# Second-tile router logits, PSUM written-bit preparation and residual seeding of the four sum banks between the output projection and the first expert pair

A Trainium2 kernel in raw Bass, reviewed for correctness before it was run.

## The reference

~~~python
import math
import jax, jax.numpy as jnp
from jax import lax
import numpy as np
D_MODEL = 1024
BATCH = 1
SEQ = 256
DEPTH = 1
EPS = 1e-5
NEG_INF = -1e30
A_HEADS = 8
A_HEAD_DIM = 64
A_WIDTH = A_HEADS * A_HEAD_DIM
A_PATTERNS = ((128, 1), (512, 4), (2048, 16))
A_QBLOCK = 64
B_HEADS = 8
B_NOPE = 64
B_ROPE = 32
B_V = 64
B_WIDTH = B_HEADS * B_V
Q_LORA = 256
KV_LORA = 128
ROPE_THETA = 10000.0
B_QBLOCK = 128
OFF_QA = 0
OFF_KA = OFF_QA + A_WIDTH
OFF_VA = OFF_KA + A_WIDTH
OFF_CQ = OFF_VA + A_WIDTH
OFF_CKV = OFF_CQ + Q_LORA
OFF_KR = OFF_CKV + KV_LORA
OFF_GA = OFF_KR + B_ROPE
OFF_GB = OFF_GA + D_MODEL
IN_COLS = OFF_GB + D_MODEL
N_EXPERTS = 32
TOP_K = 4
D_EXPERT = D_MODEL
SWIGLU_LIMIT = 7.0
SWIGLU_ALPHA = 1.702
MOE_BLOCK = 256
kernel_name = "hybrid_dilated_mla_moe_encoder"
def rmsnorm(x, g):
    xf = x.astype(jnp.float32)
    y = xf * lax.rsqrt(jnp.mean(xf * xf, axis=-1, keepdims=True) + EPS)
    return (y * g.astype(jnp.float32)).astype(x.dtype)
def alibi_slopes(n_heads):
    return 2.0 ** (-8.0 * (jnp.arange(n_heads, dtype=jnp.float32) + 1.0) / n_heads)
def dilated_pattern(q, k, v, window, dilation, slopes):
    B, S, H, Dh = q.shape
    hw = window // (2 * dilation)
    L = S // dilation
    nb = -(-L // A_QBLOCK)
    Lp = nb * A_QBLOCK
    W = A_QBLOCK + 2 * hw
    def strided(t):
        return t.reshape(B, L, dilation, H, Dh).transpose(0, 2, 1, 3, 4)
    qs = jnp.pad(strided(q), ((0, 0), (0, 0), (0, Lp - L), (0, 0), (0, 0)))
    kpad = ((0, 0), (0, 0), (hw, Lp - L + hw), (0, 0), (0, 0))
    ks = jnp.pad(strided(k), kpad)
    vs = jnp.pad(strided(v), kpad)
    qb = qs.reshape(B, dilation, nb, A_QBLOCK, H, Dh)
    kidx = jnp.arange(nb)[:, None] * A_QBLOCK + jnp.arange(W)[None, :]
    kb = ks[:, :, kidx]
    vb = vs[:, :, kidx]
    qpos = jnp.arange(nb)[:, None] * A_QBLOCK + jnp.arange(A_QBLOCK)[None, :]
    kpos = kidx - hw
    rel = kpos[:, None, :] - qpos[:, :, None]
    valid = (jnp.abs(rel) <= hw) & (kpos[:, None, :] >= 0) & (kpos[:, None, :] < L)
    dist = (jnp.abs(rel) * dilation).astype(jnp.float32)
    bias = -slopes[None, :, None, None] * dist[:, None, :, :]
    s = jnp.einsum('bdnqhe,bdnkhe->bdnhqk', qb, kb).astype(jnp.float32) * (A_HEAD_DIM ** -0.5)
    s = jnp.where(valid[:, None], s + bias, NEG_INF)
    m = jnp.max(s, axis=-1, keepdims=True)
    p = jnp.exp(s - m)
    l = jnp.sum(p, axis=-1)
    o = jnp.einsum('bdnhqk,bdnkhe->bdnqhe', (p / l[..., None]).astype(v.dtype), vb).astype(jnp.float32)
    lse = m[..., 0] + jnp.log(l)
    o = o.reshape(B, dilation, Lp, H, Dh)[:, :, :L].transpose(0, 2, 1, 3, 4).reshape(B, S, H, Dh)
    lse = lse.transpose(0, 1, 2, 4, 3).reshape(B, dilation, Lp, H)[:, :, :L]
    lse = lse.transpose(0, 2, 1, 3).reshape(B, S, H)
    return o, lse
def dilated_mixture(q, k, v):
    slopes = alibi_slopes(A_HEADS)
    outs, lses = [], []
    for window, dilation in A_PATTERNS:
        o, lse = dilated_pattern(q, k, v, window, dilation, slopes)
        outs.append(o)
        lses.append(lse)
    w = jax.nn.softmax(jnp.stack(lses, axis=0), axis=0)
    o = jnp.sum(w[..., None] * jnp.stack(outs, axis=0), axis=0)
    B, S = q.shape[0], q.shape[1]
    return o.reshape(B, S, A_WIDTH).astype(q.dtype)
def rope(x, cos, sin):
    xf = x.astype(jnp.float32)
    half = xf.shape[-1] // 2
    x1, x2 = xf[..., :half], xf[..., half:]
    return jnp.concatenate([x1 * cos - x2 * sin, x2 * cos + x1 * sin], axis=-1).astype(x.dtype)
def mla(c_q_raw, c_kv_raw, k_rope_raw, g_q, g_kv, w_uq, w_uk, w_uv):
    B, S, _ = c_q_raw.shape
    c_q = rmsnorm(c_q_raw, g_q)
    q = jnp.einsum('bsr,rhe->bshe', c_q, w_uq)
    q_nope, q_rope = q[..., :B_NOPE], q[..., B_NOPE:]
    c_kv = rmsnorm(c_kv_raw, g_kv)
    k_nope = jnp.einsum('bsr,rhe->bshe', c_kv, w_uk)
    v = jnp.einsum('bsr,rhe->bshe', c_kv, w_uv)
    pos = jnp.arange(S, dtype=jnp.float32)
    inv_freq = ROPE_THETA ** (-jnp.arange(0, B_ROPE, 2, dtype=jnp.float32) / B_ROPE)
    ang = pos[:, None] * inv_freq[None, :]
    cos, sin = jnp.cos(ang), jnp.sin(ang)
    q_rope = rope(q_rope, cos[None, :, None], sin[None, :, None])
    k_rope = rope(k_rope_raw, cos[None], sin[None])
    scale = (B_NOPE + B_ROPE) ** -0.5
    nb = S // B_QBLOCK
    qn = q_nope.reshape(B, nb, B_QBLOCK, B_HEADS, B_NOPE).transpose(1, 0, 2, 3, 4)
    qr = q_rope.reshape(B, nb, B_QBLOCK, B_HEADS, B_ROPE).transpose(1, 0, 2, 3, 4)
    def attend(blk):
        qn_b, qr_b = blk
        s = (jnp.einsum('bqhe,bkhe->bhqk', qn_b, k_nope)
             + jnp.einsum('bqhe,bke->bhqk', qr_b, k_rope)).astype(jnp.float32) * scale
        p = jax.nn.softmax(s, axis=-1)
        return jnp.einsum('bhqk,bkhe->bqhe', p.astype(v.dtype), v)
    o = lax.map(attend, (qn, qr))
    return o.transpose(1, 0, 2, 3, 4).reshape(B, S, B_WIDTH)
def moe(h, w_router, b_router, w_gu, b_gu, w_down, b_down):
    B, S, D = h.shape
    T = B * S
    xt = h.reshape(T, D)
    logits = (xt @ w_router + b_router).astype(jnp.float32)
    top_v, top_i = lax.top_k(logits, TOP_K)
    gates = jax.nn.softmax(top_v, axis=-1)
    N = T * TOP_K
    e_flat = top_i.reshape(N).astype(jnp.int32)
    tok_flat = (jnp.arange(N, dtype=jnp.int32) // TOP_K).astype(jnp.int32)
    g_flat = gates.reshape(N)
    order = jnp.argsort(e_flat)
    e_sorted = e_flat[order]
    counts = jnp.bincount(e_flat, length=N_EXPERTS).astype(jnp.int32)
    padded = (counts + MOE_BLOCK - 1) // MOE_BLOCK * MOE_BLOCK
    start = jnp.cumsum(counts) - counts
    pend = jnp.cumsum(padded)
    pstart = pend - padded
    rank = jnp.arange(N, dtype=jnp.int32) - start[e_sorted]
    dest = pstart[e_sorted] + rank
    NP = N + N_EXPERTS * MOE_BLOCK
    row_tok = jnp.full((NP,), T, dtype=jnp.int32).at[dest].set(tok_flat[order])
    row_w = jnp.zeros((NP,), jnp.float32).at[dest].set(g_flat[order])
    nblk = NP // MOE_BLOCK
    blk_start = jnp.arange(nblk, dtype=jnp.int32) * MOE_BLOCK
    blk_e = jnp.minimum(jnp.sum(pend[None, :] <= blk_start[:, None], axis=1), N_EXPERTS - 1).astype(jnp.int32)
    x_pad = jnp.concatenate([xt, jnp.zeros((1, D), xt.dtype)], axis=0)
    xb = x_pad[row_tok].reshape(nblk, MOE_BLOCK, D)
    def expert_block(args):
        xblk, e = args
        gu = xblk @ w_gu[e] + b_gu[e]
        gate = jnp.minimum(gu[:, :D_EXPERT], SWIGLU_LIMIT)
        up = jnp.clip(gu[:, D_EXPERT:], -SWIGLU_LIMIT, SWIGLU_LIMIT)
        act = (up + 1.0) * (gate * jax.nn.sigmoid(SWIGLU_ALPHA * gate))
        return act @ w_down[e] + b_down[e]
    yb = lax.map(expert_block, (xb, blk_e)).reshape(NP, D)
    out = jnp.zeros((T + 1, D), jnp.float32).at[row_tok].add(row_w[:, None] * yb.astype(jnp.float32))
    return out[:T].reshape(B, S, D).astype(h.dtype)
def setup_inputs(seed: int = 0) -> dict:
    key = jax.random.key(seed)
    ks = jax.random.split(key, 20)
    n = jax.random.normal
    f = jnp.float32
    return {
        "x": n(ks[0], (BATCH, SEQ, D_MODEL), f),
        "norm1_g": 1.0 + 0.02 * n(ks[1], (DEPTH, D_MODEL), f),
        "w_in": n(ks[2], (DEPTH, D_MODEL, IN_COLS), f) * D_MODEL ** -0.5,
        "q_a_norm_g": 1.0 + 0.02 * n(ks[3], (DEPTH, Q_LORA), f),
        "kv_a_norm_g": 1.0 + 0.02 * n(ks[4], (DEPTH, KV_LORA), f),
        "w_uq": n(ks[5], (DEPTH, Q_LORA, B_HEADS, B_NOPE + B_ROPE), f) * Q_LORA ** -0.5,
        "w_uk": n(ks[6], (DEPTH, KV_LORA, B_HEADS, B_NOPE), f) * KV_LORA ** -0.5,
        "w_uv": n(ks[7], (DEPTH, KV_LORA, B_HEADS, B_V), f) * KV_LORA ** -0.5,
        "w_a_out": n(ks[8], (DEPTH, A_WIDTH, D_MODEL), f) * A_WIDTH ** -0.5,
        "w_b_out": n(ks[9], (DEPTH, B_WIDTH, D_MODEL), f) * B_WIDTH ** -0.5,
        "w_o": n(ks[10], (DEPTH, D_MODEL, D_MODEL), f) * D_MODEL ** -0.5,
        "norm2_g": 1.0 + 0.02 * n(ks[11], (DEPTH, D_MODEL), f),
        "w_router": n(ks[12], (DEPTH, D_MODEL, N_EXPERTS), f) * D_MODEL ** -0.5,
        "b_router": 0.01 * n(ks[13], (DEPTH, N_EXPERTS), f),
        "w_gate_up": n(ks[14], (DEPTH, N_EXPERTS, D_MODEL, 2 * D_EXPERT), f) * D_MODEL ** -0.5,
        "b_gate_up": 0.02 * n(ks[15], (DEPTH, N_EXPERTS, 2 * D_EXPERT), f),
        "w_down": n(ks[16], (DEPTH, N_EXPERTS, D_EXPERT, D_MODEL), f) * D_EXPERT ** -0.5,
        "b_down": 0.02 * n(ks[17], (DEPTH, N_EXPERTS, D_MODEL), f),
        "final_g": 1.0 + 0.02 * n(ks[18], (D_MODEL,), f),
    }
def reference(x, norm1_g, w_in, q_a_norm_g, kv_a_norm_g, w_uq, w_uk, w_uv, w_a_out, w_b_out, w_o,
              norm2_g, w_router, b_router, w_gate_up, b_gate_up, w_down, b_down, final_g):
    B, S, D = x.shape
    for l in range(DEPTH):
        h = rmsnorm(x, norm1_g[l])
        z = h @ w_in[l]
        qa = z[..., OFF_QA:OFF_KA].reshape(B, S, A_HEADS, A_HEAD_DIM)
        ka = z[..., OFF_KA:OFF_VA].reshape(B, S, A_HEADS, A_HEAD_DIM)
        va = z[..., OFF_VA:OFF_CQ].reshape(B, S, A_HEADS, A_HEAD_DIM)
        o_a = dilated_mixture(qa, ka, va)
        o_b = mla(z[..., OFF_CQ:OFF_CKV], z[..., OFF_CKV:OFF_KR], z[..., OFF_KR:OFF_GA],
                  q_a_norm_g[l], kv_a_norm_g[l], w_uq[l], w_uk[l], w_uv[l])
        gate_a = jax.nn.sigmoid(z[..., OFF_GA:OFF_GB])
        gate_b = jax.nn.sigmoid(z[..., OFF_GB:IN_COLS])
        merged = gate_a * (o_a @ w_a_out[l]) + gate_b * (o_b @ w_b_out[l])
        x = x + merged @ w_o[l]
        h2 = rmsnorm(x, norm2_g[l])
        x = x + moe(h2, w_router[l], b_router[l], w_gate_up[l], b_gate_up[l], w_down[l], b_down[l])
    return rmsnorm(x, final_g)
_drawn_inputs = setup_inputs
def setup_inputs(seed=0):
    import zlib
    import numpy as np
    out = dict(_drawn_inputs(seed))
    spreads = {}
    factors = {'q_a_norm_g': 8.0,
     'kv_a_norm_g': 5.21,
     'b_gate_up': 5.153,
     'b_down': 24.136,
     'final_g': 24.584,
     'norm2_g': 3.252,
     'b_router': 4.075}
    for name, (base, spread) in spreads.items():
        noise = np.random.default_rng([zlib.crc32(name.encode()), seed]).standard_normal(out[name].shape)
        drawn = base * np.exp(spread * noise) if base else spread * noise
        out[name] = __import__('jax').numpy.asarray(drawn.astype(out[name].dtype))
    for name, factor in factors.items():
        out[name] = (out[name] * factor).astype(out[name].dtype)
    return out
~~~

## The kernel before

This version gave wrong values:

~~~text
output 0 (1, 256, 1024): relative error 3.028e-01 (under 2e-2 is asked for); farthest at (0, 151, 701): -58.18132019042969 for 12.036836624145508
~~~

Parts that the change does not touch are left out, as marked.

~~~python
import math
from contextlib import ExitStack
import numpy as np
import concourse.bass as bass
from concourse import mybir
F32 = mybir.dt.float32
I32 = mybir.dt.int32
ALU = mybir.AluOpType
ACT = mybir.ActivationFunctionType
AX_X = mybir.AxisListType.X
P = 128
D = 1024
SEQ = 256
TT = SEQ // P
KT = D // P
EPS = 1e-5
HEADS = 8
HD = 64
AW = HEADS * HD
NOPE, ROPE = 64, 32
QK_B = NOPE + ROPE
Q_RANK, KV_RANK = 256, 128
LATENT = Q_RANK + KV_RANK + ROPE
OFF_LATENT = 3 * AW
OFF_GATES = OFF_LATENT + LATENT
SCALE_A = HD ** -0.5
SCALE_B = QK_B ** -0.5
PATTERNS = ((128, 1), (512, 4), (2048, 16))
NEG = -1e30
BIG = 3e38
E = 32
TOP = 4
F = D
LIMIT, ALPHA = 7.0, 1.702
CAP = 64
ROUNDS = SEQ // CAP
BANK = 512
SLOT = 2048
RING = 24
LATE = 16
COLS = 20
FRONT = [("latent", 2), ("qk", 4), ("v", 2), ("uq", 1), ("uk", 1), ("uv", 1), ("gates", 8), ("out", 4), ("wo", 4)]
FIRST = {}
for _name, _n in FRONT:
    FIRST[_name] = sum(n for _, n in FRONT[:len(FIRST)])
N_FRONT = sum(n for _, n in FRONT)
UP_SLOTS = KT
DOWN_SLOTS = KT // 2
PER_EXPERT = UP_SLOTS + DOWN_SLOTS
PAIR = RING // PER_EXPERT
SPAN = 4
TURNS = E // PAIR
UNROLL = 2 * PAIR
def constants():
# ... lines 55 to 62 left out
    slots = np.tile(slot, (P, 1))
    before = (p[:, None] < p[None, :]).astype(np.float32)
    ones = np.ones((P, P))
    fold = np.tile(np.concatenate([np.eye(E), np.zeros((E, PAIR))], 1), (P // E, 1))
# ... lines 67 to 109 left out
def build(nc, x, x_cols, w_router, b_router, b_gate_up, b_down, final_g,
# ... lines 111 to 114 left out
    with ExitStack() as ctx:
        def sb(name, shape, dt=F32):
            return ctx.enter_context(nc.sbuf_tensor(name, shape, dt))
        def sem(name):
            return ctx.enter_context(nc.semaphore(name))
# ... lines 120 to 198 left out
        ps = ctx.enter_context(nc.psum_tensor("ps", [P, 8, BANK], F32))
        GATE, UP, Y, MIX, SUM = 0, 1, 2, 3, 4
# ... lines 201 to 266 left out
        def _(sp):
# ... lines 268 to 291 left out
            for n, (dst, src) in enumerate(front):
# ... lines 293 to 301 left out
                if n == FIRST["gates"] + 2:
                    sp.dma_start(router_w, w_router[0].rearrange("(k p) e -> p k e", p=P)).then_inc(s_mid, 16)
                    sp.dma_start(router_b, b_router[0:1, :].to_broadcast([P, E])).then_inc(s_mid, 16)
            def unit(i, g):
# ... lines 306 to 396 left out
            for t in range(TT):
                sp.wait_ge(fin_ready, t + 1)
                sp.dma_start(out_rows[:, t:t + 1, BANK:D], final[:, t:t + 1, BANK:D]).then_inc(s_out, 16)
            sp.wait_ge(s_out, 16 * 2 * TT)
        @block.gpsimd
        def _(pool):
# ... lines 403 to 428 left out
            pool.wait_ge(kr_ready, 1)
            turn(kr, kr_c, kr_b, False).then_inc(pool_step, 1)
            steps += 1
            pool.wait_ge(pool_step, steps)
# ... lines 433 to 441 left out
            pool.wait_ge(qb_ready, 2)
            turn(qb.rearrange("p t (h e) -> p t h e", h=HEADS)[:, :, :, NOPE:QK_B], rope_a, rope_b, True).then_inc(roped, 1)
            pool.wait_ge(pv_done, HEADS)
            pool.memset(y_e, 0.0).then_inc(cleared, 1)
            pool.memset(routing[:, :, :], 0.0).then_inc(moe_zero, 1)
            pool.memset(logits[:, :, E:E + TOP], BIG).then_inc(moe_zero, 1)
            pool.memset(strike[:, :, TOP:8], BIG).then_inc(moe_zero, 1)
            for n in range(2 * TT):
# ... lines 450 to 452 left out
                if n == TT - 1:
                    pool.wait_ge(logit_done, TT)
                    pool.memset(gated[:, 1], 0.0).then_inc(moe_zero, 1)
        @block.scalar
        def _(act):
            act.wait_ge(zeroed, 1)
            act.activation(warm[:, 0:1], eps[:, 0:1], ACT.Square)
            for t in range(TT):
                act.wait_ge(s_x[t], 16)
                act.activation(squared[:, t, 0:BANK], xrow[:, t, 0:BANK], ACT.Square, scale=D ** -0.5,
                               accum_out=sums[:, 12 + 2 * t:13 + 2 * t]).then_inc(squares, 1)
            for t in range(TT):
# ... lines 465 to 513 left out
                take_probsT(k)
                if k + 2 < 2 * HEADS:
                    exps(k + 2)
            for q in range(4):
                act.dma_start(up_bias[q * E:(q + 1) * E, :], b_gate_up[0][:, q * BANK:(q + 1) * BANK]).then_inc(s_bias, 16)
            act.wait_ge(freed, through("gates"))
            act.dma_start(x2, x_rows).then_inc(s_xagain, 16)
            act.wait_ge(cleared, 1)
            for n in range(2):
                act.dma_start(y_e[n * CAP:n * CAP + E, :], b_down[0][:, n * BANK:(n + 1) * BANK]).then_inc(down_bias_in, 16)
            for n in range(4):
                act.wait_ge(gz_ready, 8)
                act.activation(gateT[:, n:2 * KT:4, :], gateT[:, n:2 * KT:4, :], ACT.Sigmoid).then_inc(gates_on, 1)
            def x2_square(t, n):
                act.wait_ge(x2_ready, 2 * t + n + 1)
                act.activation(ps[:, SUM + 2 * t + n, :], x2[:, t, n * BANK:(n + 1) * BANK], ACT.Square, scale=D ** -0.5,
                               accum_out=sums[:, 4 + 2 * t + n:5 + 2 * t + n]).then_inc(x2_sq, 1)
            def last_square(part):
                act.wait_ge(x2_ready, 4 + part)
                act.wait_ge(x2_sq, 3)
                act.activation(ps[:, SUM + 2, part * SEQ:(part + 1) * SEQ], x2[:, 1, BANK + part * SEQ:BANK + (part + 1) * SEQ], ACT.Square,
                               scale=D ** -0.5, accum_out=sums[:, 7 + part:8 + part]).then_inc(x2_sq, 1)
            def open_sums(t, n, squared):
                act.wait_ge(x2_sq, squared)
                return act.activation(ps[:, SUM + 2 * t + n, :], x2[:, t, n * BANK:(n + 1) * BANK], ACT.Copy)
            x2_square(0, 0)
            x2_square(0, 1)
            act.wait_ge(x2T_ps, 2)
            act.activation(x2T[:, 4:8, :], ps[:, 1, :].rearrange("p (a b) -> p a b", a=4), ACT.Copy).then_inc(x2T_a, 1)
            open_sums(0, 0, 1)
            x2_square(1, 0)
            last_square(0)
            last_square(1)
            open_sums(0, 1, 5)
            open_sums(1, 0, 5)
            act.wait_ge(zeroed, 1)
            act.activation(warm[:, 0:1], eps[:, 0:1], ACT.Exp)
            for t in range(TT):
                act.wait_ge(top_ready, t + 1)
                last = act.activation(expo[:, t, :], logits[:, t, 0:E], ACT.Exp, bias=sums[:, 12 + t:13 + t])
            last.then_inc(expo_ready, 1)
            open_sums(1, 1, 5).then_inc(opened, 1)
            act.activation(warm[:, 1:2], eps[:, 0:1], ACT.Sigmoid)
            def take_gatedT(b, bank=MIX):
                return act.activation(gatedT[:, b].rearrange("p a b -> p (a b)"), ps[:, bank, 0:TT * P], ACT.Copy)
            act.wait_ge(first_ps, 1)
            take_gatedT(1, Y).then_inc(y_ready, 1)
            def first_pair():
                for u in range(PAIR):
                    act.wait_ge(gT_done, u + 1)
                    take_gatedT(u).then_inc(gT_ready, 1)
                    act.wait_ge(clamped, u + 1)
                    act.activation(sig, gate_c, ACT.Sigmoid, scale=ALPHA).then_inc(sig_ready, 1)
                act.wait_ge(freed, N_FRONT + PAIR * UP_SLOTS + DOWN_SLOTS)
                act.activation(y_e, ps[:, Y, :], ACT.Copy).then_inc(y_ready, 1)
                act.wait_ge(freed, N_FRONT + PAIR * PER_EXPERT)
                act.activation(y_e, ps[:, Y, :], ACT.Copy).then_inc(y_ready, 1)
            def final_square(t, n):
                act.wait_ge(*((first_banks, 2 * n + t + 1) if n + t < 2 else (scattered, 1)))
                return act.activation((x2 if n else final)[:, t, BANK:D], ps[:, SUM + 2 * t + n, :], ACT.Square, scale=D ** -0.5,
                                      accum_out=sums[:, 4 + 2 * t + n:5 + 2 * t + n]).then_inc(fin_sq, 1)
            def last_pair():
                for u in range(PAIR):
                    act.wait_ge(gT_done, E - PAIR + u + 1)
                    take_gatedT(u).then_inc(gT_ready, 1)
                    act.wait_ge(clamped, E - PAIR + u + 1)
                    act.activation(sig, gate_c, ACT.Sigmoid, scale=ALPHA).then_inc(sig_ready, 1)
                act.wait_ge(freed, N_FRONT + E * PER_EXPERT - DOWN_SLOTS)
# ... lines 582 to 587 left out
                act.wait_ge(freed, N_FRONT + E * PER_EXPERT)
                act.activation(y_e[:, SEQ:BANK], ps[:, GATE, 0:SEQ], ACT.Copy).then_inc(y_ready, 1)
            def experts(i):
                for u in range(UNROLL):
                    e = i * UNROLL + u
                    if isinstance(i, int) and (e < PAIR or e >= E - PAIR):
                        continue
                    act.wait_ge(gT_done, e + 1)
# ... lines 596 to 608 left out
            with act.If(any_over > 0):
# ... lines 610 to 625 left out
                for t in range(TT):
                    act.activation(x2[:, t, 0:BANK], ps[:, SUM + 2 * t, :], ACT.Square, scale=D ** -0.5,
                                   accum_out=sums[:, 4 + 2 * t:5 + 2 * t]).then_inc(v_again, 1)
                act.nop()
            for t in range(TT):
                final_square(t, 1)
            def last_scale(t):
                act.wait_ge(power, 6 + t)
                act.activation(final[:, t, 0:BANK], final[:, t, 0:BANK], ACT.Copy, scale=sums[:, 2 + t:3 + t]).then_inc(fin_odd, 1)
                act.wait_ge(fin_odd, t + 1)
                act.dma_start(out_rows[:, t:t + 1, 0:BANK], final[:, t:t + 1, 0:BANK]).then_inc(s_out, 16)
            act.wait_ge(weighed, 2)
            for t in range(TT):
# ... lines 639 to 641 left out
        def _(dve):
            step = [0]
            def step_wait():
                dve.wait_ge(dve_step, step[0])
            def stepped(ins):
                ins.then_inc(dve_step, 1)
                step[0] += 1
# ... lines 649 to 652 left out
            for t in range(TT):
                dve.wait_ge(s_x[t], 16)
                stepped(dve.tensor_tensor_reduce(squared[:, t, BANK:D], xrow[:, t, BANK:D], xrow[:, t, BANK:D], 1.0 / D, 0.0,
                                                 ALU.mult, ALU.add, sums[:, 13 + 2 * t:14 + 2 * t]))
                step_wait()
# ... lines 658 to 661 left out
            for t in range(TT):
                dve.wait_ge(power, t + 1)
                dve.tensor_scalar(diag[:, t, :], ident, sums[:, 2 + t:3 + t], None, ALU.mult).then_inc(diag_ready, 1)
            dve.wait_ge(row_ready, 1)
            for j in range(4):
# ... lines 667 to 669 left out
            dve.wait_ge(lat_sq, TT)
            stepped(dve.tensor_tensor(sums[:, 12:14], sums[:, 2:4], sums[:, 2:4], ALU.mult))
            step_wait()
            dve.scalar_tensor_tensor(out=sums[:, 8:10], in0=sums[:, 4:6], scalar=1.0 / Q_RANK, in1=sums[:, 12:14], op0=ALU.mult, op1=ALU.mult)
            stepped(dve.scalar_tensor_tensor(out=sums[:, 10:12], in0=sums[:, 6:8], scalar=1.0 / KV_RANK, in1=sums[:, 12:14], op0=ALU.mult, op1=ALU.mult))
            step_wait()
            dve.tensor_scalar(sums[:, 8:12], sums[:, 8:12], EPS, None, ALU.add).then_inc(ms, 1)
# ... lines 677 to 679 left out
            dve.wait_ge(power, 3)
            stepped(dve.tensor_tensor(sums[:, 8:12].rearrange("p (a t) -> p a t", a=2), sums[:, 8:12].rearrange("p (a t) -> p a t", a=2),
                                      sums[:, 2:4].unsqueeze(1).to_broadcast([P, 2, TT]), ALU.mult))
            step_wait()
# ... lines 684 to 695 left out
            def maxes(k):
                dve.wait_ge(s_done, k + 1)
                b = k % 2
                if k < HEADS:
# ... lines 700 to 702 left out
                    for t in range(TT):
                        at = P * (TT - 1 - t)
                        stepped(dve.tensor_tensor_reduce(probs[:, b, t, :], ps[:, b, t * SEQ:(t + 1) * SEQ], bias_a[:, b, at:at + SEQ], 1.0, -BIG,
                                                         ALU.add, ALU.max, soft[:, b, 6 + t:7 + t]))
                else:
                    stepped(dve.tensor_reduce(soft[:, b, 6:8], ps[:, b, :].rearrange("p (a b) -> p a b", a=TT), AX_X, ALU.max))
                step_wait()
                dve.tensor_scalar(soft[:, b, 0:2], soft[:, b, 6:8], -1.0 if k < HEADS else -SCALE_B, None, ALU.mult).then_inc(max_ready, 1)
            def norms(k):
                b = k % 2
                dve.wait_ge(exp_done, k + 1)
                stepped(dve.reciprocal(soft[:, b, 4:6], soft[:, b, 2:4]))
                step_wait()
                for t in range(TT):
# ... lines 717 to 721 left out
            def take_gates(g):
                dve.wait_ge(freed, FIRST["gates"] + g + 1)
                dve.tensor_copy(gateT[:, 2 * g:2 * g + 2, :], ps[:, 6 + g % 2, :].rearrange("p (a b) -> p a b", a=2)).then_inc(gz_ready, 1)
            for p in range(HEADS // 2):
                for k in (2 * p, 2 * p + 1):
# ... lines 727 to 740 left out
            dve.wait_ge(s_mid, 32)
            dve.tensor_tensor(router_w, router_w, g2_col.unsqueeze(2).to_broadcast([P, KT, E]), ALU.mult).then_inc(router_ready, 1)
            for k in range(HEADS, 2 * HEADS):
                if k + 2 < 2 * HEADS:
                    maxes(k + 2)
                    norms(k + 2)
                if k > HEADS and k % 2 == 0:
                    take_o(k // 2 - 1)
                if k - HEADS < 7:
                    take_gates(k - HEADS + 1)
            take_o(7)
            for d in range(KT):
                dve.wait_ge(ab_done, d + 1)
                dve.wait_ge(gates_on, d % 4 + 1)
                stepped(dve.tensor_tensor(gateT[:, d:d + KT + 1:KT, :], gateT[:, d:d + KT + 1:KT, :],
                                          ps[:, d % 4, :].rearrange("p (a b) -> p a b", a=2), ALU.mult))
                step_wait()
                dve.tensor_tensor(gateT[:, d, :], gateT[:, d, :], gateT[:, KT + d, :], ALU.add).then_inc(merged, 1)
            dve.wait_ge(s_const, 16)
            dve.wait_ge(s_xagain, 16)
            dve.wait_ge(s_bias, 16 * 4)
            dve.wait_ge(moe_zero, 3)
            def residual(t, n):
                dve.wait_ge(*((wo_done, 1), (wo_done, 1), (freed, FIRST["wo"] + 2))[2 * t + n])
                a, z = n * BANK, (n + 1) * BANK
                dve.tensor_tensor(x2[:, t, a:z], x2[:, t, a:z], ps[:, SUM + 2 * t + n, :], ALU.add).then_inc(x2_ready, 1)
            def last_residual(part):
                dve.wait_ge(freed, FIRST["wo"] + 3 + part)
                a, z = BANK + part * SEQ, BANK + (part + 1) * SEQ
                dve.tensor_tensor(x2[:, 1, a:z], x2[:, 1, a:z], ps[:, SUM + (3, 1)[part], 0:SEQ], ALU.add).then_inc(x2_ready, 1)
            def take_x2T(t):
                dve.wait_ge(x2T_ps, 2 * t + 1)
                dve.tensor_copy(x2T[:, 0:4, :], ps[:, 2 * t, :].rearrange("p (a b) -> p a b", a=4)).then_inc(x2T_v, 1)
            def take_last_x2T(part):
                dve.wait_ge(x2T_ps, 4 + part)
                dve.tensor_copy(x2T[:, 4 + 2 * part:6 + 2 * part, :],
                                ps[:, (MIX, UP)[part], 0:2 * P].rearrange("p (a b) -> p a b", a=2)).then_inc(x2T_v, 1)
            def mean_square(t):
                return dve.scalar_tensor_tensor(out=sums[:, 2 + t:3 + t], in0=sums[:, 4 + 2 * t:5 + 2 * t], scalar=EPS,
                                                in1=sums[:, 5 + 2 * t:6 + 2 * t], op0=ALU.add, op1=ALU.add)
            def choose(t):
                dve.wait_ge(power, 4 + t)
                dve.wait_ge(logit_done, t + 1)
                stepped(dve.scalar_tensor_tensor(out=logits[:, t, 0:E], in0=ps[:, (GATE, SUM + 3)[t], 0:E], scalar=sums[:, 2 + t:3 + t],
                                                 in1=router_b[:, :], op0=ALU.mult, op1=ALU.add))
                step_wait()
                stepped(dve.max(best[:, t, :], logits[:, t, 0:E]))
                step_wait()
                stepped(dve.tensor_copy(strike[:, t, 0:TOP], best[:, t, 0:TOP]))
                step_wait()
                stepped(dve.match_replace(struck[:, t, :], strike[:, t, :], logits[:, t, :], -BIG))
                step_wait()
                dve.tensor_scalar(chosen[:, t, :], struck[:, t, 0:E], -BIG, None, ALU.is_equal).then_inc(chosen_ready, 1)
                dve.tensor_scalar(sums[:, 12 + t:13 + t], best[:, t, 0:1], -1.0, None, ALU.mult).then_inc(top_ready, 1)
            def build_places(r):
                return dve.tensor_scalar(places[:, :, r * E:(r + 1) * E], places[:, :, 0:E], -float(CAP * r), None, ALU.add)
            def first_picks(t):
                dve.wait_ge(chosen_ready, t + 1)
                dve.wait_ge(count_done, t + 1)
                stepped(dve.scalar_tensor_tensor(out=places[:, t, 0:E], in0=ps[:, UP, t * E:(t + 1) * E], scalar=1.0, in1=chosen[:, t, :],
                                                 op0=ALU.add, op1=ALU.mult))
                step_wait()
                for b in range(PAIR):
                    last = dve.tensor_scalar(pick[:, t, b * CAP:(b + 1) * CAP], slots, places[:, t, b:b + 1], sums[:, 2 + t:3 + t],
                                             ALU.is_equal, ALU.mult)
                last.then_inc(pick_ready, 1)
            def take_xT(to, rows, k):
                n = to.shape[2]
                scale = g2_col[:, k:k + n].unsqueeze(2).unsqueeze(3).to_broadcast([P, n, PAIR, CAP])
                return dve.tensor_tensor(to.rearrange("p u k s -> p k u s"), rows.rearrange("p (k u s) -> p k u s", k=n, u=PAIR), scale, ALU.mult)
            residual(0, 0)
            residual(0, 1)
            take_x2T(0)
            dve.wait_ge(x2_sq, 2)
            mean_square(0).then_inc(ms, 1)
            choose(0)
            residual(1, 0)
# ... lines 818 to 821 left out
            dve.wait_ge(x2_sq, 4)
            stepped(dve.tensor_tensor(sums[:, 9:10], sums[:, 6:7], sums[:, 7:8], ALU.add))
            last_residual(1)
            take_last_x2T(1)
# ... lines 826 to 830 left out
            dve.wait_ge(gathered_low, 1)
            take_xT(homes(0, 0)[:, :, 0:2], ps[:, GATE, 0:SEQ], 0).then_inc(xT_low, 1)
            dve.wait_ge(gathered_mid, 1)
            take_xT(homes(0, 0)[:, :, 2:4], ps[:, MIX, 0:SEQ], 2).then_inc(xT_mid, 1)
# ... lines 835 to 847 left out
            def clamp_gate():
                return dve.tensor_scalar(gate_c, ps[:, GATE, :], LIMIT, None, ALU.min)
            def clamp_up():
                return dve.tensor_scalar(up_c, ps[:, UP, :], LIMIT, -LIMIT, ALU.min, ALU.max)
            for r in range(1, ROUNDS):
                stepped(build_places(r))
            dve.wait_ge(count_done, 3)
            for r in range(ROUNDS):
                stepped(dve.tensor_scalar(over[0:1, r * E:(r + 1) * E], totals, float(CAP * r), None, ALU.is_gt))
            stepped(dve.tensor_reduce(sums[0:1, 14:15], totals, AX_X, ALU.max))
            step_wait()
            dve.tensor_scalar(over[0:1, ROUNDS * E:ROUNDS * E + 1], sums[0:1, 14:15], float(CAP), None, ALU.is_gt).then_inc(over_ready, 1)
            dve.wait_ge(expo_ready, 1)
            stepped(dve.tensor_tensor(expo[:, :, :], expo[:, :, :], chosen[:, :, :], ALU.mult))
            step_wait()
            stepped(dve.tensor_reduce(sums[:, 4:6], expo[:, :, :], AX_X, ALU.add))
            step_wait()
            stepped(dve.reciprocal(sums[:, 6:8], sums[:, 4:6]))
            step_wait()
            for t in range(TT):
# ... lines 868 to 989 left out
        def _(pe):
# ... lines 991 to 1044 left out
            def turn_probs(k):
# ... lines 1046 to 1048 left out
                for c in range(TT):
                    for t in range(TT):
                        last = pe.transpose(ps[:, 2 + k % 2, c * SEQ + t * P:c * SEQ + (t + 1) * P], probs[:, k % 2, t, c * P:(c + 1) * P], ident)
                last.then_inc(pT_ps, 1)
            def attend(p):
# ... lines 1054 to 1075 left out
            def latent_part(n):
# ... lines 1077 to 1086 left out
                for t in range(TT):
                    last = pe.matmul(ps[:, 6 + t, :], cT[:, 2, t * P:(t + 1) * P], slot(FIRST[name], AW), start=True, stop=True)
                last.then_inc(freed, 1)
            for p in range(HEADS // 2):
                for k in (2 * p, 2 * p + 1):
                    turn_probs(k)
                    if k % 2 == 0 and k + 2 < HEADS:
                        scores_a(p + 1)
                if p == 0:
# ... lines 1096 to 1101 left out
            for p in range(HEADS // 2):
                if p == 1:
                    pe.wait_ge(o_ready, HEADS // 2)
                for m, rows in enumerate((qb4, kcat)):
                    if p >= 2:
                        pe.wait_ge((bq_ready, bk_ready)[m], p - 1)
                    for o in range(2):
                        for t in range(TT):
                            last = pe.transpose(ps[0:QK_B, 4 + (2 * p + m + 2) % 4, o * SEQ + t * P:o * SEQ + (t + 1) * P],
                                                rows[:, t, 2 * p + o, :], ident)
                    last.then_inc(bT_ps, 1)
            def gates(g):
# ... lines 1114 to 1129 left out
            def mix_out(d, m):
                w = slot(FIRST["out"] + d // 4 * 2 + m, 4, BANK)
                for c in range(4):
                    last = pe.matmul(ps[:, d % 4, m * SEQ:(m + 1) * SEQ], w[:, c, d % 4 * P:(d % 4 + 1) * P], oT[:, 4 * m + c, :],
# ... lines 1134 to 1142 left out
                if p == HEADS - 1:
                    arrived(FIRST["out"])
                    mix_out(0, 0)
                    mix_out(1, 0)
                attend(p)
            mix_out(2, 0)
            mix_out(3, 0).then_inc(freed, 1)
            pe.wait_ge(o_ready, HEADS)
            arrived(FIRST["out"] + 1)
            for d in range(4):
                mix_out(d, 1).then_inc(ab_done, 1)
            arrived(FIRST["out"] + 2)
            arrived(FIRST["out"] + 3)
            for d in range(4, KT):
                pe.wait_ge(merged, d - 3)
                last = mix_out(d, 0)
                if d in (4, 7):
                    last.then_inc(freed, 1)
                mix_out(d, 1).then_inc(ab_done, 1)
            def turn_rows(t, j):
                pe.wait_ge(x2_ready, 2 * t + j + 1)
                for k in range(4):
                    a = (4 * j + k) * P
                    last = pe.transpose(ps[:, 2 * t + j, k * P:(k + 1) * P], x2[:, t, a:a + P], ident)
                last.then_inc(x2T_ps, 1)
            def turn_last_rows(part):
                pe.wait_ge(x2_ready, 4 + part)
                for k in range(2):
                    a = (4 + 2 * part + k) * P
                    last = pe.transpose(ps[:, (MIX, UP)[part], k * P:(k + 1) * P], x2[:, 1, a:a + P], ident)
                last.then_inc(x2T_ps, 1)
            def route(t, ks):
                for k in ks:
                    last = pe.matmul(ps[:, (GATE, SUM + 3)[t], 0:E], x2T[:, k, :], router_w[:, k, :], start=k == 0, stop=k == KT - 1)
                    if k == KT - 1:
                        last.then_inc(logit_done, 1)
            def project(t, k, n):
                at = (FIRST["wo"] + 2 * n) % LATE
                return pe.matmul(ps[:, SUM + 2 * t + n, :], gateT[:, k, t * P:(t + 1) * P], ring[:, at:at + 2, k * SEQ:(k + 1) * SEQ],
                                 start=k == 0, stop=k == KT - 1)
            def project_quarter(q, k):
                at = (FIRST["wo"] + 2 + q) % LATE
                return pe.matmul(ps[:, SUM + (3, 1)[q], 0:SEQ], gateT[:, k, P:2 * P], ring[:, at, k * SEQ:(k + 1) * SEQ],
                                 start=k == 0, stop=k == KT - 1)
            for q in range(4):
                arrived(FIRST["wo"] + q)
            for k in range(KT):
                pe.wait_ge(merged, k + 1)
                for n in range(2):
                    last = project(0, k, n)
                if k == 0:
                    last.then_inc(freed, 1)
            last.then_inc(wo_done, 1)
            def picked(bank, q, k, t, first, last):
                return pe.matmul(ps[:, bank, q * 2 * CAP:(q + 1) * 2 * CAP], x2[:, t, k * P:(k + 1) * P], pick[:, t, :], start=first, stop=last,
                                 skip_group_check=True)
            def gather_first(t, ks):
                for k in ks:
                    bank, q = ((GATE, k), (MIX, k - 2), (Y, k - 4))[min(k // 2, 2)]
                    last = picked(bank, q, k, t, t == 0 and q == 0, t == TT - 1)
                return last
            pe.wait_ge(router_ready, 1)
            pe.wait_ge(s_const, 16)
            for k in range(KT):
                last = project(1, k, 0)
                if k == 3:
                    turn_rows(0, 0)
                    turn_rows(0, 1)
                if k == 5:
                    pe.wait_ge(x2T_v, 1)
                    pe.wait_ge(x2T_a, 1)
                    route(0, range(KT))
            last.then_inc(freed, 2)
            for k in range(KT):
                last = project_quarter(0, k)
                if k == 2:
                    pe.wait_ge(chosen_ready, 1)
                    pe.matmul(ps[:, UP, 0:E], before, chosen[:, 0, :], start=True, stop=True).then_inc(count_done, 1)
                if k == 5:
                    turn_rows(1, 0)
            last.then_inc(freed, 1)
            pe.wait_ge(x2_sq, 2)
            for k in range(KT):
                last = project_quarter(1, k)
                if k == 1:
                    pe.wait_ge(pick_ready, 1)
                    gather_first(0, range(0, 2))
                if k == 2:
                    turn_last_rows(0)
                if k == 4:
                    pe.wait_ge(x2T_v, 2)
                    route(1, range(0, 4))
                if k == 6:
                    pe.wait_ge(x2T_v, 3)
                    route(1, range(4, 6))
            last.then_inc(freed, 1)
            gather_first(0, range(2, 4))
            turn_last_rows(1)
            gather_first(0, range(4, 6))
            pe.wait_ge(x2T_v, 4)
            route(1, range(6, 8))
            gather_first(0, range(6, 8))
            pe.matmul(ps[:, UP, E:2 * E], ones, chosen[:, 0, :], start=True, stop=False)
            pe.wait_ge(chosen_ready, 2)
            pe.matmul(ps[:, UP, E:2 * E], before, chosen[:, 1, :], start=False, stop=True).then_inc(count_done, 1)
            for t in range(TT):
                last = pe.matmul(ps[:, MIX, SEQ:SEQ + E], ones, chosen[:, t, :], start=False, stop=t == TT - 1, skip_group_check=True)
            last.then_inc(count_done, 1)
            pe.wait_ge(pick_ready, 2)
            gather_first(1, range(0, 2)).then_inc(gathered_low, 1)
            gather_first(1, range(2, 4)).then_inc(gathered_mid, 1)
            def gather(k, bank=UP):
                for t in range(TT):
                    last = picked(bank, k % 4, k, t, t == 0, t == TT - 1)
                return last
            def gather_over():
                for k in range(KT):
                    for t in range(TT):
                        last = pe.matmul(ps[:, MIX, k * CAP:(k + 1) * CAP], x2[:, t, k * P:(k + 1) * P], pick[:, t, 0:CAP], start=t == 0, stop=t == TT - 1)
                return last
            def turn(rows, bank=MIX):
                for c in range(4):
                    last = pe.transpose(ps[:, bank, c * P:(c + 1) * P], rows[:, c * P:(c + 1) * P], ident)
                return last
            def turn_gated(b, bank=MIX):
                for t in range(TT):
                    last = pe.transpose(ps[:, bank, t * P:(t + 1) * P], gated[:, b, t, :], ident)
                return last
            def lhs(rows, k):
                a = k % 4 * P + k // 4 * CAP
                return rows[:, a:a + CAP]
            def halves(at):
                return ring[:, at, 0:F], ring[:, at, F:2 * F]
            def up_tile(x, k, w, up_sem):
                for bank in (UP, GATE):
                    for n in range(2):
                        last = pe.matmul(ps[n * CAP:(n + 1) * CAP, bank, :], x, w[bank - GATE][:, n * BANK:(n + 1) * BANK],
                                         start=k == 0, stop=k == KT - 1, skip_group_check=True)
                    if bank == UP and k == KT - 1:
                        last.then_inc(up_sem, 1)
                return last
            def up_biases(b):
                for bank, n in ((GATE, 0), (UP, 1), (GATE, 1), (UP, 0)):
                    rows = slice(E * (2 * (bank - GATE) + n), E * (2 * (bank - GATE) + n + 1))
                    pe.matmul(ps[n * CAP:(n + 1) * CAP, bank, :], expert_row[rows, b, :], up_bias[rows, :], start=False, stop=False,
                              skip_group_check=True)
            def spare_lhs(pair):
                return lambda k: spare[pair % 2][:, k % 4 // 2, k % 2 * P + k // 4 * CAP:k % 2 * P + (k // 4 + 1) * CAP]
            def down_tile(k, w, first, last, act_of=lambda k: lhs(actT, k), bank=Y):
                for n in range(2):
                    done = pe.matmul(ps[n * CAP:(n + 1) * CAP, bank, :], act_of(k), w[:, n * BANK:(n + 1) * BANK],
                                     start=first, stop=last, skip_group_check=True)
                return done
            def scatter(b, n):
                t, half = divmod(n, 2)
                rows = slice(half * CAP, (half + 1) * CAP)
                return pe.matmul(ps[:, SUM + n, :], gatedT[rows, b, t, :], y_e[rows, :], start=False, stop=False, skip_group_check=True)
            pe.wait_ge(down_bias_in, 32)
            pe.wait_ge(xT_low, 1)
            def fine_count(turn, at):
                return 16 * (front_loads(at) + sum(fine(n, at) for n in range(turn + 1)))
            def first_pair():
# ... lines 1305 to 1310 left out
                def first_down(u, act_of):
                    for j in range(DOWN_SLOTS):
                        w = first_weights(u * PER_EXPERT + UP_SLOTS + j)
                        down_tile(2 * j, w[0], j == 0, False, act_of)
                        down_tile(2 * j + 1, w[1], False, j == DOWN_SLOTS - 1, act_of).then_inc(freed, 1)
                for k in range(KT):
                    if k == 2:
                        gather_first(1, range(4, 8)).then_inc(gathered, 1)
                        pe.wait_ge(xT_mid, 1)
                    if k == 4:
# ... lines 1321 to 1366 left out
            def last_pair():
# ... lines 1368 to 1392 left out
                for j in range(DOWN_SLOTS):
                    w = last_weights(UP_SLOTS + j)
                    down_tile(2 * j, w[0], j == 0, False, spare_lhs(1))
                    down_tile(2 * j + 1, w[1], False, j == DOWN_SLOTS - 1, spare_lhs(1)).then_inc(freed, 1)
                    if j == 1:
                        pe.wait_ge(gT_ready, E)
# ... lines 1399 to 1406 left out
                def scatter_half(half):
                    for m, (t, n) in enumerate(((0, 0), (1, 1), (0, 1), (1, 0))):
# ... lines 1409 to 1415 left out
                        else:
                            done.then_inc(scattered if half and m == 3 else first_banks, 1)
                for half in range(2):
                    for k in range(KT):
# ... lines 1420 to 1439 left out
            def experts(i):
                static = isinstance(i, int)
                for u in range(UNROLL):
# ... lines 1443 to 1476 left out
                    for j in range(DOWN_SLOTS):
                        w = use(UP_SLOTS + j)
                        down_tile(2 * j, w[0], j == 0, False)
                        down_tile(2 * j + 1, w[1], False, j == DOWN_SLOTS - 1).then_inc(freed, 1)
                    pe.wait_ge(xT_ready, e + 2)
            first_pair()
# ... lines 1483 to 1522 left out
INPUTS = ["x", "w_router", "b_router", "b_gate_up", "b_down", "final_g"]
FRONT_WEIGHTS = ["w_in", "w_uq", "w_uk", "w_uv", "w_a_out", "w_b_out", "w_o"]
def kernel(**inputs):
# ... lines 1526 to 1536 left out
    for name, a in given.items():
        arrays[f"in_{name}"] = a
        args.append(nc.dram_tensor(f"in_{name}", a.shape, mybir.dt.from_np(a.dtype), kind="ExternalInput").ap())
    out = nc.dram_tensor("out", (1, SEQ, D), F32, kind="ExternalOutput").ap()
# ... lines 1541 to 1543 left out
~~~

## The change

The four banks from SUM on are seeded with the residual by ScalarE copies, and the expert scatters then add to them with `start=False`, so every column must already carry its written bit. The change moves the second tile's router logits to columns SEQ:SEQ+E of bank SUM+3 and drops their `start`, so they no longer clear the bits that the quarter projection set. Two filler matmuls set the bits on the columns of SUM+1 and SUM+3 that nothing else writes. ScalarE seeds SUM+1 only after `logit_done` reaches TT, and part of the first gather moves behind the routing.

~~~diff
--- before.py
+++ after.py
@@ -543,10 +543,11 @@
             open_sums(0, 0, 1)
             x2_square(1, 0)
             last_square(0)
             last_square(1)
+            open_sums(1, 0, 5)
+            act.wait_ge(logit_done, TT)
             open_sums(0, 1, 5)
-            open_sums(1, 0, 5)
             act.wait_ge(zeroed, 1)
             act.activation(warm[:, 0:1], eps[:, 0:1], ACT.Exp)
             for t in range(TT):
                 act.wait_ge(top_ready, t + 1)
@@ -780,9 +781,9 @@
                                                 in1=sums[:, 5 + 2 * t:6 + 2 * t], op0=ALU.add, op1=ALU.add)
             def choose(t):
                 dve.wait_ge(power, 4 + t)
                 dve.wait_ge(logit_done, t + 1)
-                stepped(dve.scalar_tensor_tensor(out=logits[:, t, 0:E], in0=ps[:, (GATE, SUM + 3)[t], 0:E], scalar=sums[:, 2 + t:3 + t],
+                stepped(dve.scalar_tensor_tensor(out=logits[:, t, 0:E], in0=(ps[:, GATE, 0:E], ps[:, SUM + 3, SEQ:SEQ + E])[t], scalar=sums[:, 2 + t:3 + t],
                                                  in1=router_b[:, :], op0=ALU.mult, op1=ALU.add))
                 step_wait()
                 stepped(dve.max(best[:, t, :], logits[:, t, 0:E]))
                 step_wait()
@@ -1172,9 +1173,11 @@
                     last = pe.transpose(ps[:, (MIX, UP)[part], k * P:(k + 1) * P], x2[:, 1, a:a + P], ident)
                 last.then_inc(x2T_ps, 1)
             def route(t, ks):
                 for k in ks:
-                    last = pe.matmul(ps[:, (GATE, SUM + 3)[t], 0:E], x2T[:, k, :], router_w[:, k, :], start=k == 0, stop=k == KT - 1)
+                    bank, a = ((GATE, 0), (SUM + 3, SEQ))[t]
+                    last = pe.matmul(ps[:, bank, a:a + E], x2T[:, k, :], router_w[:, k, :], start=t == 0 and k == 0, stop=k == KT - 1,
+                                     skip_group_check=True)
                     if k == KT - 1:
                         last.then_inc(logit_done, 1)
             def project(t, k, n):
                 at = (FIRST["wo"] + 2 * n) % LATE
@@ -1237,12 +1240,13 @@
                     route(1, range(4, 6))
             last.then_inc(freed, 1)
             gather_first(0, range(2, 4))
             turn_last_rows(1)
-            gather_first(0, range(4, 6))
+            for bank, a in ((SUM + 1, SEQ), (SUM + 3, SEQ + E)):
+                pe.matmul(ps[:, bank, a:BANK], ident, gateT[:, 0, 0:BANK - a], start=False, stop=True, skip_group_check=True)
             pe.wait_ge(x2T_v, 4)
             route(1, range(6, 8))
-            gather_first(0, range(6, 8))
+            gather_first(0, range(4, 8))
             pe.matmul(ps[:, UP, E:2 * E], ones, chosen[:, 0, :], start=True, stop=False)
             pe.wait_ge(chosen_ready, 2)
             pe.matmul(ps[:, UP, E:2 * E], before, chosen[:, 1, :], start=False, stop=True).then_inc(count_done, 1)
             for t in range(TT):
~~~

## The check

The check is the build for the chip, then a run in the instruction-level simulator with its race detector on. The run must end, and the outputs must be finite and agree with the reference within bounds. The ways it can end:

A. it passes
B. a data race: two accesses to the same memory (SBUF, PSUM or DRAM) that nothing orders, a PSUM bank conflict among them
C. a semaphore race: a wait that different increments can meet, or an increment or clear that is not ordered with a wait and can change what the wait sees
D. deadlock or hang: instructions wait on each other for ever, whether the build finds the cycle, the simulator stops, or the run times out
E. NaN or inf turns up in an output or on the way
F. wrong values: finite, but they differ from the reference by more than the check allows
G. a read of memory that was never written or still holds another tile's data, or an access out of bounds
H. the build refuses the kernel: no space, an operand or instruction that the hardware rules do not allow, or a check of the builder such as low-precision accumulation
I. the chip stops the program with an error

## The review, before the run

**Cause of the old error.** By the Trainium skill's PSUM page, `start` clears the bits of the whole 2 KiB bank, and a VectorE or ScalarE write sets none.
- Before, `project_quarter(1)` left bank 5 with bits on 0:256 only, and `route(1)` left bank 7 with bits on 0:32 only.
- The first scatter therefore overwrote the residual elsewhere. The worst point, token 151 column 701, is bank 7 column 189, which fits.

**Bits now.**
- Bank 4 and bank 6 are fully set by `project(0,k,0)` and `project(1,k,0)`.
- Bank 5 has 0:256 from quarter 1 and 256:512 from the filler.
- Bank 7 has 0:256 from quarter 0, 256:288 from `route(1)` and 288:512 from the filler (224 columns).
- The first `route(1)` matmul finds 256:288 clear because quarter 0's `start` cleared the bank. It overwrites, then accumulates. `choose(1)` reads the same columns. Numerics look right.

**Bank 7 ordering.** `turn_last_rows(0)` waits for `x2_ready` 4, so `last_residual(0)` has read the bank before `route(1)` begins. `choose(1)` waits for `logit_done` 2, which follows the filler on PE. `open_sums(1, 1, 5)` comes after both `top_ready` waits. Safe.

**Bank 5 ordering.** PE waited for `x2_sq` 2 before quarter 1. It waited for `x2_ready` 5 in `turn_last_rows(1)`, so `last_residual(1)` is done before the filler. ScalarE's `open_sums(0, 1, 5)` now waits for `logit_done` TT, after the filler. Safe.

**Bank 6.** The moved `open_sums(1, 0, 5)` still waits for all five squares. Safe.

**Bank Y.** The gather of k=4..7 is one run with one `start` at k=4. `x2T_v` 2 already showed that bank 2 was read. Safe.

**Counts and deadlock.** `logit_done` gets two increments, one per tile, and Pool already waits for TT. When ScalarE stops there it has issued all five `x2_sq` increments and `x2T_a`. The path to `logit_done` 2 (quarter 1, `last_residual(1)`, `turn_last_rows(1)`, `take_last_x2T(1)`) needs nothing later from it. No cycle.

**Shapes and build.** `ident` is [P,P]. `gateT[:, 0, 0:256]` and `gateT[:, 0, 0:224]` match their outputs, all fp32, with `skip_group_check`. Fine.

**Least trusted: the filler's moving operand, `gateT[:, 0, 0:BANK - a]`.** Until now the last reader of `gateT` was quarter 1, and the `last.then_inc(freed, 1)` after it takes `freed` to N_FRONT = 27. The fillers are issued after that increment, behind `gather_first(0, range(2, 4))` and `turn_last_rows(1)`.

`gateT` is 16×256 fp32, or 16 KiB per partition: exactly two 8 KiB slots. The ring takes 24×8 = 192 KiB of 224, leaving at most 32 KiB outside it. Live beside `gateT` are `x2` (8 KiB), `x2T` (4), `up_bias` and `y_e` (2 each), `router_w`, `pick`, constants and routing tables. That does not comfortably leave 16 KiB more.

The front cycles through only LATE = 16 slots, so slots 16..23 look like its scratch, and `gateT` very likely lies there. The natural gate for the first expert load into that slot is `freed` at N_FRONT. SP may then write the slot while PE still has the fillers to read, and no later semaphore orders that DMA behind them.

The values would not matter, because ScalarE overwrites those columns, but the race detector sees a DMA write against an unordered PE read. `x2`, which PE has already waited for and which stays resident, would have avoided this.

The allocation and SP's late-slot waits are not shown. If `gateT` overlays expert scratch first written after `gathered_low`, or if the slot waits on something later, the read is safe and the kernel should pass.

Chances: A 39%, B 48%, C 1%, D 2%, E 1%, F 6%, G 1%, H 2%, I 0%.

Forecast: B.

## The result

The version failed with a data race.

~~~text
RaceCondition: Single-core race (core 0)
READ(ring) without proper synchronization with prior op WRITE(ring) that updates slot_loaded21 to 16, but this READ only waited on slot_loaded21 >= 0. The prior op is SDMA packets on HWDGE queue of SP (qSPDynamicHW) engines 0,1,2,3,4,5,6,7,8,9,10,11,12,13,14,15 (#66 on engine 0).
Prior Instruction I-150 :  SP DMACopy out=[dt.float32@ring_set+43008:[[49152, 128], [1, 2048]]] in=[dt.float32@in_down_set+1050624:[[8192, 128], [1, 2048]]] queue=qSPDynamicHW mode=Copy oob_is_err=True cce_op=AluOpType.bypass single_packet=False ant_dge_precooked=True  update:S[slot_loaded21]+=16
Current Instruction I-2384 :  PE Matmult out=[dt.float32@ps_set+2816:[[4096, 128], [1, 256]]] in=[dt.float32@ring_set+43008:[[49152, 128], [1, 256]], dt.float32@const_set:[[226, 128], [1, 128]]] start_tensor_calc=False stop_tensor_calc=True tile_size=(128, 128) tile_position=(0, 0) 
~~~

## The repair

A later version passed the same check. Against the failing version:

~~~diff
--- before.py
+++ after.py
@@ -1236,19 +1236,19 @@
                     pe.wait_ge(x2T_v, 2)
                     route(1, range(0, 4))
                 if k == 6:
                     pe.wait_ge(x2T_v, 3)
                     route(1, range(4, 6))
             last.then_inc(freed, 1)
             gather_first(0, range(2, 4))
             turn_last_rows(1)
             for bank, a in ((SUM + 1, SEQ), (SUM + 3, SEQ + E)):
-                pe.matmul(ps[:, bank, a:BANK], ident, gateT[:, 0, 0:BANK - a], start=False, stop=True, skip_group_check=True)
+                pe.matmul(ps[:, bank, a:BANK], ident, router_w.rearrange("p k e -> p (k e)")[:, 0:BANK - a], start=False, stop=True, skip_group_check=True)
             pe.wait_ge(x2T_v, 4)
             route(1, range(6, 8))
             gather_first(0, range(4, 8))
             pe.matmul(ps[:, UP, E:2 * E], ones, chosen[:, 0, :], start=True, stop=False)
             pe.wait_ge(chosen_ready, 2)
             pe.matmul(ps[:, UP, E:2 * E], before, chosen[:, 1, :], start=False, stop=True).then_inc(count_done, 1)
             for t in range(TT):
                 last = pe.matmul(ps[:, MIX, SEQ:SEQ + E], ones, chosen[:, t, :], start=False, stop=t == TT - 1, skip_group_check=True)
             last.then_inc(count_done, 1)
~~~

## Why

The racing read is the new filler matmul:

`pe.matmul(ps[:, bank, a:BANK], ident, gateT[:, 0, 0:BANK - a], start=False, stop=True, skip_group_check=True)`

**Reading the message.**
- The output offset is `ps_set+2816`, and 2816 = 5·512 + 256. That is bank `SUM + 1` from column SEQ, so this is the first of the two fillers.
- The operand starts at `ring_set+43008`, and 43008 = 21·2048. So `gateT[:, 0]` begins at ring slot 21.
- The DMA reads `in_down_set+1050624` = 1048576 + 2048, which is expert 1 at offset 2048. It is the second down slot, j = 1.
- `PER_EXPERT` is 12 and `UP_SLOTS` is 8, so expert 1's slots start at 12 and its down slots at 20. j = 1 lands in slot 21, as the message says.

**Order of events.** Every matmul of the output projection that reads `gateT` ends with quarter 1. The `last.then_inc(freed, 1)` after that quarter completes the `wo` group's four increments (2, 1, 1) and brings `freed` to 27 = `N_FRONT`. In the printed lines of the version before, PE did not touch `gateT` after that.

The fillers come later in PE's program, behind that increment, `gather_first(0, range(2, 4))` and `turn_last_rows(1)`. A load released by `freed` at 27, or by anything earlier, can therefore write slot 21 before or during the filler. PE has not waited for the load either: the tool says the read "only waited on slot_loaded21 >= 0". Neither direction is ordered, and the detector stopped at the first filler. The second reads `gateT[:, 0, 0:224]`, 224 of the same 256 columns, and has the same defect.

**What the repair does.** Its one changed line replaces the moving operand with `router_w.rearrange("p k e -> p (k e)")[:, 0:BANK - a]`. `router_w` has KT·E = 256 columns, enough for the 256 and the 224 that are needed. PE has already passed `pe.wait_ge(router_ready, 1)`, and `route(1, range(6, 8))` still reads `router_w` after the fillers, so it has to be live there.

The fillers no longer read slot 21. The unordered access is removed, not hidden from the check. The operand's values were never needed: the fillers exist to set written bits, and `open_sums(0, 1, 5)` and `open_sums(1, 1, 5)` then write those columns.

The rest of the earlier change stays as it was: the moved logits, the dropped `start`, the wait on `logit_done` and the merged gather of k = 4..7. The later version passed with them, so they did not cause this failure, and the passing values support the written-bit plan.

**Not settled.** SP's wait before the slot-21 load is among the lines left out. `freed` at `N_FRONT` fits, because a contiguous `gateT` has the eight rows that the projection reads exactly filling slot 21, and the version before ran to a value comparison. That is an inference.

## On a chip

Probably only the checker objects: the filler's data is overwritten by ScalarE's residual copies, reading slot 21 does not alter the weights arriving there, and the Trainium skill's PSUM page has a matmul write set the bits of its output columns. This rests on the code and that page; no chip run is shown.

## The review in hindsight

The review was right in both letter and place. The deciding step was to treat the filler's throwaway operand as a real read, and to note that it is issued after the `last.then_inc(freed, 1)` that takes `freed` to 27. From there it asked whose memory `gateT` occupies.

With the allocation left out, it used arithmetic. `gateT` is 16 KiB, exactly two slots. The ring is 192 of 224 KiB. The front uses only LATE = 16 slots. It concluded that `gateT` very likely lies among slots 16..23, and the tool shows slot 21. Its clause "no later semaphore orders that DMA behind them" agrees with the report, in which the load comes before the read and nothing orders the two.

Its suggested substitute was `x2`, and the passing version used `router_w`. Both rest on the same idea, an operand that PE has already waited for and that stays live. No run of the `x2` variant is shown.

## What to carry to other kernels

A matmul issued only for a side effect, such as setting written bits, still reads both its operands, and a race detector holds those reads to the same rules as any other. When a change adds a reader of a buffer, find the increment that tells others the buffer is free and check that the new read must be complete before that increment fires. For an operand whose values do not matter, take one that the same engine has already waited for and still reads later, with no write to it in between.
